# Adaptive-norm block with Fourier mixing, bidirectional gated recurrence and routed experts

A Trainium2 kernel in raw Bass, and a series of changes to it. Each change is traced through the code, then its result is given.

The kernel normalizes and modulates ten 128-row tiles of context and sequence tokens, mixes the sequence tokens through a Fourier path and all ten tiles through a bidirectional gated recurrence over ten steps, projects and normalizes the result, and adds a shared expert and routed experts. SP, ACT, PE, DVE and Pool each run their own program, and one large SBUF tensor, `arena`, is reused phase by phase through fixed column offsets. PE accumulates into eight PSUM banks that ACT and DVE empty. The routed experts run in a dynamic loop of `np_` trips with two blocks each: Pool gathers rows, PE multiplies, ACT and DVE each fill one half of `yB`, and Pool adds `yB` into `acc` by an indirect scatter. All order between engines and DMAs comes from named semaphores whose counts are written out by hand.

## The inputs

The reference program's inputs, by name, type and shape:

~~~text
x: float32 [1, 1024, 1024]
c: float32 [1, 1024]
ctx: float32 [1, 256, 1024]
c_ctx: float32 [1024]
w_ada: float32 [1, 1024, 6144]
b_ada: float32 [1, 6144]
w_in: float32 [1, 1024, 2576]
conv_w: float32 [1, 3, 3, 1024]
conv_b: float32 [1, 1024]
gate_b: float32 [1, 2, 2, 4]
head_g: float32 [1, 512]
w_out: float32 [1, 1024, 1024]
ln1_g: float32 [1, 1024]
ln1_b: float32 [1, 1024]
w_router: float32 [1, 1024, 64]
router_bias: float32 [1, 64]
w_expert_gu: float32 [1, 64, 1024, 512]
w_expert_down: float32 [1, 64, 256, 1024]
w_shared_gu: float32 [1, 1024, 512]
w_shared_down: float32 [1, 256, 1024]
ln2_g: float32 [1, 1024]
ln2_b: float32 [1, 1024]
~~~

## The kernel

This version passes the check below. Parts that the changes do not touch are left out, as marked.

~~~python
from contextlib import ExitStack
import numpy as np
import concourse.bass as bass
from concourse import mybir
P = 128
D = 1024
KT = D // P
SEQ = 1024
CTX = 256
NTC = CTX // P
NTX = SEQ // P
NT = NTC + NTX
HEADS = 4
DH = 128
DM = HEADS * DH
DF = 512
VW = DH + 1
NE = 64
TOPK = 8
DE = 256
ROWS_OUT = SEQ + P
XW = D + NE
MAXB = P
NBUF = 4
WE = KT * 2 * DE + (DE // P) * D
ALPHA = 2.0 ** 0.25
EPS = 1e-5
KSCALE = DH ** -0.5
ROUTED = 2.5
BIG = 1e30
NEV = SEQ // 4 + 1
NOD = SEQ // 4
GW = 66
GH = 18
ALU = mybir.AluOpType
ACT = mybir.ActivationFunctionType
AX = mybir.AxisListType.X
# ... lines 38 to 40 left out
C_ID, C_REV, C_MF, C_MB, C_ONE, C_LT, C_IOTA, C_SEL = (i * P for i in range(8))
C_HALF = C_SEL + 8 * P
C_PADROW = C_HALF + 16
C_TOK = C_PADROW + 1
C_P = C_TOK + 8
C_CD = C_P + 7
C_END = C_CD + 256
# ... lines 48 to 76 left out
def build(nc, a, out):
    ctx = ExitStack()
    with ctx:
        def sb(name, cols, dt=F32, parts=P):
            return ctx.enter_context(nc.sbuf_tensor(name, [parts, cols], dt))
        sems = {}
        def sem(name):
            if name not in sems:
                sems[name] = ctx.enter_context(nc.semaphore(name))
            return sems[name]
        cst = sb("cst", C_END)
        arena = sb("arena", 48188)
        A0, B0, C0, D0 = 0, 10240, 19496, 39996
        def at(o, n):
            return arena[:, o:o + n]
# ... lines 92 to 104 left out
        veps = sb("veps", NT)
        rstd = sb("rstd", NT)
        G = sb("G", NT * 32)
        mprev = sb("mprev", NT + 1)
        COL = sb("COL", NT * 48)
        dgl = sb("dgl", NT * 8)
        DEC = sb("DEC", NT * 8)
        den = sb("den", 4)
        rec = sb("rec", 4)
        rowt = sb("rowt", 512, parts=1)
        idxg = sb("idxg", 2, U32)
        idxs = sb("idxs", 2, U32)
        zrow = sb("zrow", P, parts=8)
        hst = sb("hst", 24)
        hmv = sb("hmv", 16)[:, :].rearrange("p (b h n) -> p b h n", b=2, h=4)
        hveps = sb("hveps", 8)[:, :].rearrange("p (b h) -> p b h", b=2)
        hrstd = sb("hrstd", 8)[:, :].rearrange("p (b h) -> p b h", b=2)
        mvj = sb("mvj", 4)[:, :].rearrange("p (b n) -> p b n", b=2)
        mvk = sb("mvk", 4)[:, :].rearrange("p (b n) -> p b n", b=2)
        psum = ctx.enter_context(nc.psum_tensor("psum", [P, 8 * 512], F32))
        psN = psum[:, 3 * 512:5 * 512]
        psY = psum[:, 5 * 512:7 * 512]
        def bank(i):
            return psum[:, 512 * i:512 * i + 512]
        ada = [at(C0, 8192).rearrange("p (k n) -> p k n", k=8), at(C0 + 8192, 8192).rearrange("p (k n) -> p k n", k=8)]
        piece = [at(D0, 4096).rearrange("p (k n) -> p k n", k=4), at(D0 + 4096, 4096).rearrange("p (k n) -> p k n", k=4)]
        xin = [at(B0 + 1024 * (t % 9), 1024) for t in range(NT)]
        uT = at(A0, 10240).rearrange("p (k n) -> p k n", k=8)
        wf = at(C0 + 16396, 4096).rearrange("p (k n) -> p k n", k=8)
        fT = at(C0, 4096).rearrange("p (c n) -> p c n", c=4)
        EO = at(C0 + 4096, 8192).rearrange("p (s c n) -> p s c n", s=8, c=4)
        CSW = 2 * NEV + 2 * NOD
        CS = at(C0 + 12288, 4 * CSW).rearrange("p (j n) -> p j n", j=4)
        qtmp = at(C0 + 16400, 2 * 260).rearrange("p (b n) -> p b n", b=2)
        mixT = at(D0, 8192).rearrange("p (k n) -> p k n", k=8)
        wqk = at(B0, 8192).rearrange("p (k n) -> p k n", k=8)
        cbuf = [at(D0 + 1188 * i, 1188).rearrange("p (r c) -> p r c", r=GH) for i in range(2)]
        cacc = at(D0 + 2376, 1024).rearrange("p (r c) -> p r c", r=16)
        cbufc = at(D0 + 3400, 258)
        caccc = at(D0 + 3658, 256)
        qkT = at(C0, 8192).rearrange("p (c n) -> p c n", c=8)
        kTc = at(C0 + 8192, 1024).rearrange("p (c n) -> p c n", c=4)
        wvog = at(C0 + 9216, 8320).rearrange("p (k n) -> p k n", k=8)
        V = at(B0, NT * 4 * VW).rearrange("p (t h n) -> p t h n", t=NT, h=4)
        O = at(B0 + NT * 4 * VW, 4096).rearrange("p (t n) -> p t n", t=NTX)
        NR = NT * P
        def row(o):
            return arena[0:8, o:o + NR]
        Ra, Rf, Rl = row(D0), row(D0 + NR), row(D0 + 2 * NR)
        Ri, Rw, Re = (row(C0 + 9216 + i * NR) for i in range(3))
        Rb, Rm = (row(C0 + 17536 + i * NR) for i in range(2))
        Rrev = [row(C0 + 9216 + (3 + i) * NR) for i in range(3)]
        kM = at(A0, 5120).rearrange("p (t n) -> p t n", t=NT)
        H = at(A0 + 5120, 4096).rearrange("p (t n) -> p t n", t=NTX)
        qI = at(A0 + 9216, 1024).rearrange("p (b n) -> p b n", b=2)
        HB = C0 + 9216 + 3 * NR
        Dt = at(HB, 1024).rearrange("p (b n) -> p b n", b=2)
# ... lines 162 to 165 left out
        og = at(HB + 512, 512)
        wout = at(C0, 8192).rearrange("p (k n) -> p k n", k=8)
        x1 = at(A0, 8192).rearrange("p (t n) -> p t n", t=NTX)
        g1B, lg1, lb1 = (at(B0 + i * 1024, 1024) for i in range(3))
        xres = at(B0 + 3072, 2048).rearrange("p (b n) -> p b n", b=2)
        ytmp = at(B0 + 5120, 2048).rearrange("p (b n) -> p b n", b=2)
        tT = at(C0 + 8192, 8192).rearrange("p (k n) -> p k n", k=8)
        lnt = at(C0 + 16384, 2 * 1024).rearrange("p (b n) -> p b n", b=2)
        wr = at(B0, 512).rearrange("p (k n) -> p k n", k=8)
        rbB = at(B0 + 512, 64)
        KB = B0 + 1024
        sc, bs, rp, mk, wt, sl, t512, t512b = (at(KB + i * 512, 512) for i in range(8))
        KC = KB + 8 * 512
# ... lines 179 to 188 left out
        zpad = at(KC + 848, XW)
        oneP = at(C0 + 18432, 256).rearrange("p (b n) -> p b n", b=2)
        oneB = at(C0 + 18688, 256).rearrange("p (b n) -> p b n", b=2)
        Ttmp = at(C0 + 18944, 256).rearrange("p (b n) -> p b n", b=2)
        idxT = sb("idxT", P + 2, U32)
        tbl = sb("tbl", 3 * P, I32, parts=1)
# ... lines 195 to 202 left out
        MB = W0 + NBUF * WE
# ... lines 204 to 210 left out
        t_dram = nc.dram_tensor("t_rows", [ROWS_OUT, XW], F32, kind="Internal").ap()
        acc = nc.dram_tensor("moe_sum", [ROWS_OUT, D], F32, kind="Internal").ap()
        grow = nc.dram_tensor("gate_rows", [2, D], F32, kind="Internal").ap()
        def drows(w, n0, n1):
            return w.rearrange("(p k) n -> p k n", k=8)[:, :, n0:n1]
        def tiles_of(s):
            return (s, NTC - 1 - s) if s < NTC else (s, NTC + NT - 1 - s)
        ABJOBS = [(i, j, cp) for i, j in enumerate((0, 4, 1, 5, 2, 6, 3, 7)) for cp in range(2)]
        QKJOBS = [(c, part) for c in range(8) for part in range(3 if c >= 4 else 2)]
        JOBS = [(s, d, tiles_of(s)[d]) for s in range(NT) for d in range(2)]
        NJ = len(JOBS)
        FIRSTX = 2 * NTC
        PIECES = [(3, 0), (3, 1), (4, 0), (4, 1), (2, 0), (2, 1), (5, 0), (5, 1)]
        XG = [0] * 2 + [1] * 4 + [2] * 4
        GROUPS = [(0, 2), (2, 4), (6, 4)]
        block = ctx.enter_context(nc.Block())
        S = sem
        @block.sync
        def _(sp):
# ... lines 230 to 234 left out
            for m in range(2):
                sp.dma_start(ada[m], drows(a["w_ada"], m * D, (m + 1) * D)).then_inc(S(f"ada_in{m}"), 16)
            for t in range(3, 9):
                sp.dma_start(xin[t], a["toks"][P * t:P * t + P, :]).then_inc(S(f"x_in{XG[t]}"), 16)
            sp.dma_start(wf, drows(a["w_f"], 0, DF)).then_inc(S("wf_in"), 16)
            sp.wait_ge(S("tr_done"), 8)
            sp.dma_start(xin[9], a["toks"][P * 9:P * 10, :]).then_inc(S("x_in2"), 16)
            sp.dma_start(convw[:, :], a["conv_wt"]).then_inc(S("small_in"), 16)
            sp.dma_start(convb[:, :], a["conv_bt"]).then_inc(S("small_in"), 16)
            sp.dma_start(gateb[0:8, :], a["gate_bt"]).then_inc(S("small_in"), 16)
            for i, (m, h) in enumerate(PIECES):
                if i >= 2:
                    sp.wait_ge(S("piece_used"), i - 1)
                sp.dma_start(piece[i % 2], drows(a["w_ada"], m * D, (m + 1) * D)[:, 4 * h:4 * h + 4, :]).then_inc(S(f"piece_in{i % 2}"), 16)
                if i == 2:
                    sp.wait_ge(S("ada_done"), 2)
                    sp.dma_start(CS, a["dft"].rearrange("(j p) n -> p j n", p=P)).then_inc(S("cs_in"), 16)
                if i == 3:
                    sp.wait_ge(S("tr_done"), 24)
                    sp.dma_start(wqk, drows(a["w_qk"], 0, D)).then_inc(S("wqk_in"), 16)
            sp.wait_ge(S("fourier_mm"), 16)
            sp.wait_ge(S("qtmp_used"), 8)
            sp.dma_start(wvog, drows(a["w_vog"], 0, 1040)).then_inc(S("wvog_in"), 16)
            sp.wait_ge(S("N_done"), 16)
            sp.wait_ge(S("h_done"), 16)
            sp.dma_start(wout, a["w_out"].rearrange("(k p) n -> p k n", p=P)).then_inc(S("wout_in"), 16)
            sp.dma_start(hgB, a["head_g"].to_broadcast([P, DM])).then_inc(S("wout_in"), 16)
            sp.wait_ge(S("mix_ready"), NTX)
            sp.wait_ge(S("grow_out"), 64)
            sp.dma_start(g1B, grow[0:1, :].to_broadcast([P, D])).then_inc(S("rows1_in"), 16)
            sp.dma_start(lg1, a["ln1_g"].to_broadcast([P, D])).then_inc(S("rows1_in"), 16)
            sp.dma_start(lb1, a["ln1_b"].to_broadcast([P, D])).then_inc(S("rows1_in"), 16)
            sp.dma_start(ytmp[:, 0], a["b_ada"][0:1, 2 * D:3 * D].to_broadcast([P, D])).then_inc(S("rows1_in"), 16)
            for j in range(NTX):
                if j >= 2:
                    sp.wait_ge(S("res_used"), j - 1)
                sp.dma_start(xres[:, j % 2, :], a["toks"][P * (NTC + j):P * (NTC + j + 1), :]).then_inc(S(f"xres_in{j % 2}"), 16)
                if j >= 1:
                    sp.wait_ge(S("ln_ready"), j)
                    sp.dma_start(t_dram[P * (j - 1):P * j, 0:D], lnt[:, (j - 1) % 2, :]).then_inc(S(f"t_out{(j - 1) % 2}"), 16)
            sp.wait_ge(S("ln_ready"), NTX)
            sp.dma_start(t_dram[P * (NTX - 1):P * NTX, 0:D], lnt[:, (NTX - 1) % 2, :]).then_inc(S(f"t_out{(NTX - 1) % 2}"), 16)
            sp.wait_ge(S("proj_done"), NTX)
            sp.dma_start(wsgu, drows(a["w_shared_gu"], 0, 2 * DE)).then_inc(S("ws_in"), 16)
            sp.dma_start(wsd, a["w_shared_down"].rearrange("(p k) n -> p k n", k=2)).then_inc(S("ws_in"), 16)
            sp.dma_start(wr, drows(a["w_router"], 0, NE)).then_inc(S("wr_in"), 16)
            sp.dma_start(rbB, a["router_bias"].to_broadcast([P, NE])).then_inc(S("wr_in"), 16)
            sp.wait_ge(S("wt_ready"), 1)
            sp.dma_start(t_dram[0:SEQ, D:XW].rearrange("(t p) n -> p t n", p=P), wt.rearrange("p (t n) -> p t n", t=8)).then_inc(S("pad_out"), 16)
            sp.wait_ge(S("zpad_ready"), 1)
            sp.dma_start(t_dram[SEQ:ROWS_OUT, :], zpad).then_inc(S("pad_out"), 16)
            sp.dma_start(acc[SEQ:ROWS_OUT, :], zpad[:, 0:D]).then_inc(S("pad_out"), 16)
            for j in range(NTX):
                sp.wait_ge(S("sy_act"), j + 1)
                sp.wait_ge(S("sy_dve"), j + 1)
                sp.dma_start(acc[P * j:P * j + P, :], yB[:, j % 2, :]).then_inc(S(f"acc_out{j % 2}"), 16)
            for i in range(2):
# ... lines 292 to 317 left out
        def _(pool):
            def rstd_of(var_ready, v, col, done):
                pool.wait_ge(*var_ready)
                pool.tensor_scalar(veps[:, col:col + 1], v, EPS, None, ALU.add).then_inc(S("pool_step"), 1)
                n["p"] += 1
                pool.wait_ge(S("pool_step"), n["p"])
                pool.tensor_tensor(rstd[:, col:col + 1], veps[:, col:col + 1], cst[:, C_HALF:C_HALF + 1], ALU.pow).then_inc(S(done), 1)
            n = {"p": 0}
            pool.wait_ge(S("const_in"), 32)
            for t in range(NT):
                rstd_of((S("mv_ready"), t + 1), mv[:, 2 * t + 1:2 * t + 2], t, "rstd_ready")
            pool.wait_ge(S("piece_used"), 8)
            pool.memset(at(D0, 2376), 0.0).then_inc(S("cbuf_zero"), 1)
            pool.memset(cbufc, 0.0).then_inc(S("cbuf_zero"), 1)
# ... lines 332 to 363 left out
            pool.wait_ge(S("pad_out"), 48)
            pool.sem_inc(S("y_free"), 1)
            def gather(col, p, nth):
                pool.tensor_copy(idxg[:, p:p + 1], idxT[:, col]).then_inc(S("idx_copied"), 1)
                pool.wait_ge(S("idx_copied"), nth)
                pool.sem_inc(S("pool_pass"), 1)
                pool.indirect_dma_start(out=xg[:, p], out_offset=None, in_=t_dram[:, :],
                                        in_offset=bass.IndirectOffsetOnAxis(ap=idxg[:, p:p + 1], axis=0)).then_inc(S(f"gathered{p}"), 16)
# ... lines 372 to 374 left out
            with pool.Fori(0, np_) as i:
                for p in range(2):
                    pool.wait_ge(S("m_hx"), 2 * i + (p + 1))
                    pool.wait_ge(S("m_xt"), 2 * i + (p + 1))
                    gather(bass.ds(2 * i + (p + 2), 1), p, 4 * i + (2 * p + 3))
                    pool.wait_ge(S("scattered"), 32 * i + 16 * p)
                    pool.sem_inc(S("y_free"), 1)
                    pool.tensor_copy(idxs[:, p:p + 1], idxT[:, bass.ds(2 * i + p, 1)]).then_inc(S("idx_copied"), 1)
                    pool.wait_ge(S("idx_copied"), 4 * i + (2 * p + 4))
# ... lines 384 to 386 left out
                    pool.indirect_dma_start(out=acc[:, :], out_offset=bass.IndirectOffsetOnAxis(ap=idxs[:, p:p + 1], axis=0),
                                            in_=yB[:, p], in_offset=None, compute_op=ALU.add).then_inc(S("scattered"), 16)
            pool.wait_ge(S("scattered"), 32 * np_)
            for p in range(2):
                pool.wait_ge(S(f"gathered{p}"), 16 * np_ + 16)
# ... lines 392 to 398 left out
        def _(act):
            def copy(o, i):
                return act.activation(o, i, ACT.Copy)
# ... lines 402 to 404 left out
            for g, (t0, nt) in enumerate(GROUPS):
                for k in range(0, 8, 2):
# ... lines 407 to 409 left out
                    act.activation(uT[:, k, P * t0:P * (t0 + nt)], bank(q % 4)[:, 0:P * nt], ACT.Identity,
                                   scale=modc[:, 16 + 2 * k + w:17 + 2 * k + w], bias=modc[:, 2 * k + w:2 * k + w + 1]).then_inc(S("uT_act"), 1)
            def grow_out(m):
                for h in range(2):
                    act.wait_ge(S("piece_used"), 6 + 2 * m)
                    if 2 * m + h >= 1:
                        act.wait_ge(S("grow_out"), 16 * (2 * m + h))
                    copy(rowt[:, :], bank(6 if h == 0 else 0)[0:1, :]).then_inc(S("grow_put"), 1)
                    act.wait_ge(S("grow_put"), 2 * m + h + 1)
                    act.dma_start(grow[m:m + 1, 512 * h:512 * h + 512], rowt[:, :]).then_inc(S("grow_out"), 16)
            for i in range(8):
                act.wait_ge(S("f_done"), i + 1)
                c, h = i // 2, i % 2
                copy(fT[:, c, 512 * h:512 * h + 512], bank(4 + i % 2)).then_inc(S("f_evac"), 1)
                if i == 5:
                    grow_out(0)
            grow_out(1)
            for q, (idx, j, cp) in enumerate(ABJOBS):
                if idx % 2 == 0:
                    act.wait_ge(S("ab_done"), q + 1)
                    copy(EO[:, j, 2 * cp:2 * cp + 2, :], bank(1 + q % 3).rearrange("p (c n) -> p c n", c=2)).then_inc(S("ab_act"), 1)
            for c in range(4):
                for g, w in ((0, NEV), (1, NOD)):
                    act.wait_ge(S("fourier_mm"), 4 * c + 2 * g + 2)
                    if c:
                        act.wait_ge(S("qtmp_used"), 2 * (c - 1) + g + 1)
                    copy(qtmp[:, g, 0:w], bank((0 if c % 2 else 4) + 2 * g + 1)[:, 0:w]).then_inc(S("qtmp_ready"), 1)
            act.wait_ge(S("cbuf_zero"), 2)
            act.wait_ge(S("small_in"), 48)
            for c in range(9):
                if c < 8:
                    for q, (cc, part) in enumerate(QKJOBS):
                        if cc != c:
                            continue
                        act.wait_ge(S("qk_done"), q + 1)
                        if part == 0 and c >= 2:
                            act.wait_ge(S("conv_done"), c - 1)
                        if part == 2 and c >= 5:
                            act.wait_ge(S("conv_done"), c)
                        if part < 2:
                            copy(cbuf[c % 2][:, 1 + 8 * part:9 + 8 * part, 1:65], bank(q % 4).rearrange("p (r c) -> p r c", r=8)).then_inc(S("cv_evac"), 1)
                        else:
                            copy(cbufc[:, 1:257], bank(q % 4)[:, 0:256]).then_inc(S("cv_evac"), 1)
                if c >= 1:
                    act.wait_ge(S("conv_done"), c)
                    x = c - 1
                    act.activation(qkT[:, x, :], cacc.rearrange("p r c -> p (r c)"), ACT.Silu, bias=convb[:, x:x + 1]).then_inc(S("silu_done"), 1)
                    if x >= 4:
                        act.activation(kTc[:, x - 4, :], caccc, ACT.Silu, bias=convb[:, x:x + 1]).then_inc(S("siluc_done"), 1)
            act.wait_ge(S("rows_evac"), 6)
            act.activation(Rl, Rf, ACT.Abs).then_inc(S("rl_step"), 1)
            act.wait_ge(S("rl_step"), 1)
            act.activation(Rl, Rl, ACT.Exp, scale=-1.0).then_inc(S("rl_step"), 1)
            act.wait_ge(S("rl_step"), 2)
            act.activation(Rl, Rl, ACT.Ln, bias=1.0).then_inc(S("rl_step"), 1)
            for t in range(NT):
                act.wait_ge(S("v_done"), t + 1)
                copy(V[:, t, :, 0:DH], bank(4 + t % 2).rearrange("p (h n) -> p h n", h=4)).then_inc(S("v_evac"), 1)
                if t >= NTC:
                    act.wait_ge(S("o_done"), t - NTC + 1)
                    act.activation(O[:, t - NTC], bank(6), ACT.Tanh, scale=0.5).then_inc(S("o_evac"), 1)
            act.wait_ge(S("wargs_ready"), 3)
            for i, r in enumerate((Rw, Re, Ri)):
                act.activation(r, r, ACT.Exp).then_inc(S("rows_exp"), 1)
            act.wait_ge(S("rows_exp"), 3)
            for r, o in zip((Ra, Rw, Re), Rrev):
                copy(o.rearrange("p (s n) -> p s n", s=NT), r.rearrange("p (s n) -> p s n", s=NT)[:, :, ::-1]).then_inc(S("rows_rev"), 1)
            for t in range(NT):
                act.wait_ge(S("kM_done"), t + 1)
                act.mul(kM[:, t], bank(t % 2), KSCALE).then_inc(S("kM_evac"), 1)
            act.wait_ge(S("cols_ready"), 1)
            for x in range(16):
                s, d, t = JOBS[x + FIRSTX]
                act.wait_ge(S("SD_done"), x + 1)
                if x >= 2:
                    act.wait_ge(S("N_done"), x - 1)
                for h in range(4):
                    c0 = s * 48 + 12 * d + h
                    ins = act.activation(Dt[:, x % 2, P * h:P * h + P], bank(2 if x % 2 == 0 else 5)[:, P * h:P * h + P], ACT.Exp, bias=COL[:, c0:c0 + 1])
# ... lines 489 to 500 left out
            for j in range(NTX):
                act.wait_ge(S("sgu_done"), j + 1)
                act.activation(sg[:, j % 2], bank(3 + j % 2)[:, 0:DE], ACT.Silu).then_inc(S("s_sg"), 1)
                act.wait_ge(S("sht_done"), j + 1)
                copy(hT[:, j % 2], bank(7)[:, 0:2 * P].rearrange("p (k n) -> p k n", k=2)).then_inc(S("s_hT"), 1)
                act.wait_ge(S("sdown_done"), j + 1)
                if j >= 2:
                    act.wait_ge(S(f"acc_out{j % 2}"), 16 * (j // 2))
                copy(yB[:, j % 2, 0:512], bank(5)).then_inc(S("sy_act"), 1)
            def x_evac(p):
                for k in range(4):
                    ins = act.activation(xT[:, p, k], bank(0)[:, P * k:P * k + P], ACT.Identity,
                                         scale=modc[:, 48 + 2 * k:49 + 2 * k], bias=modc[:, 32 + 2 * k:33 + 2 * k])
                ins.then_inc(S("m_xa"), 1)
            act.wait_ge(S("m_xt"), 1)
            x_evac(0)
            act.wait_ge(S("table_ready"), 1)
            np_ = act.value_load(npair[0:1, 0:1], min_val=1, max_val=MAXB // 2)
            with act.Fori(0, np_) as i:
                for p in range(2):
                    b1 = 2 * i + (p + 1)
                    act.wait_ge(S("m_gu"), b1)
                    act.activation(sg[:, p], bank(3 + p)[:, 0:DE], ACT.Silu).then_inc(S("m_sg"), 1)
                    act.wait_ge(S("m_ht"), b1)
                    copy(hT[:, p], bank(7)[:, 0:2 * P].rearrange("p (k n) -> p k n", k=2)).then_inc(S("m_hT"), 1)
                    act.wait_ge(S("m_xt"), 2 * i + (p + 2))
                    x_evac(1 - p)
                    act.wait_ge(S("block_done"), b1)
                    act.wait_ge(S("y_free"), 2 * i + (p + 1))
                    copy(yB[:, p, 0:512], bank(5)).then_inc(S("m_ya"), 1)
        @block.tensor
        def _(pe):
            mm = pe.matmul
            def ada_cols(w, kc, k, rhs, base, start):
                return mm(bank(7)[:, base + 2 * k:base + 2 * k + 2], w[:, kc % w.shape[1], k::8], rhs, start=start, stop=False, skip_group_check=True)
            pe.wait_ge(S("sil_ready"), 1)
            for m in range(2):
                pe.wait_ge(S(f"ada_in{m}"), 16)
                for kc in range(8):
                    for k in range(8):
                        ins = ada_cols(ada[m], kc, k, silc[:, 2 * kc:2 * kc + 2], 16 * m, m == 0 and kc == 0 and k == 0)
                ins.then_inc(S("ada_done"), 1)
            pe.wait_ge(S("const_in"), 32)
            for g, (t0, nt) in enumerate(GROUPS):
                pe.wait_ge(S("xn_ready"), t0 + nt)
                for k in range(8):
                    q = 8 * g + k
                    if q >= 4:
                        pe.wait_ge(S("uT_act") if q % 2 == 0 else S("uT_dve"), (q - 4) // 2 + 1)
                    for i in range(nt):
                        ins = pe.transpose(bank(q % 4)[:, P * i:P * i + P], xin[t0 + i][:, k::8], ident)
                    ins.then_inc(S("tr_done"), 1)
            pe.wait_ge(S("uT_act"), 12)
            pe.wait_ge(S("uT_dve"), 12)
            pe.wait_ge(S("wf_in"), 16)
            pe.wait_ge(S("mod_ready"), 2)
            for i in range(8):
# ... lines 558 to 560 left out
                for k in range(8):
                    ins = mm(bank(4 + i % 2), wf[:, k, P * c:P * c + P], uT[:, k, CTX + 512 * h:CTX + 512 * h + 512], start=(k == 0), stop=(k == 7))
                ins.then_inc(S("f_done"), 1)
                m, ph = PIECES[i]
                pe.wait_ge(S(f"piece_in{i % 2}"), 16 * (i // 2 + 1))
                if m in (3, 4):
                    for kc in range(4 * ph, 4 * ph + 4):
                        for k in range(8):
                            ins = ada_cols(piece[i % 2], kc, k, silc[:, 2 * kc:2 * kc + 2], 16 * (m - 1), m == 3 and kc == 0 and k == 0)
                    ins.then_inc(S("piece_used"), 1)
                else:
                    if (m, ph) == (5, 0):
                        pe.wait_ge(S("grow_put"), 2)
                    for kc in range(4 * ph, 4 * ph + 4):
                        for h2 in range(2):
                            ins = mm(bank(6 if h2 == 0 else 0)[0:1, :], silc[:, 2 * kc:2 * kc + 1], piece[i % 2][:, kc % 4, 512 * h2:512 * h2 + 512],
                                     start=(kc == 0), stop=(kc == 7))
                    ins.then_inc(S("piece_used"), 1)
            pe.wait_ge(S("f_evac"), 8)
            for q, (idx, j, cp) in enumerate(ABJOBS):
# ... lines 581 to 619 left out
            for r, (s0, ns) in enumerate(((0, 4), (4, 4), (8, 2))):
                for gate in range(2):
                    q = 2 * r + gate
                    if q >= 4:
                        pe.wait_ge(S("rows_evac"), q - 3)
                    for i in range(ns):
                        tf, tb = tiles_of(s0 + i)
# ... lines 627 to 643 left out
            pe.wait_ge(S("siluc_done"), 4)
            pe.wait_ge(S("rows_evac"), 6)
            for t in range(NT):
                if t >= 2:
# ... lines 648 to 667 left out
            def rows_of(r, s, d, n=P):
                src = r[:, P * s:P * s + P]
                return src[:, ::-1] if d else src
# ... lines 671 to 684 left out
            def update(q, half, b):
                s, d, t = JOBS[q]
                for i in range(2):
                    h = 2 * half + i
                    ins = mm(bank(b)[:, 256 * i:256 * i + VW], kM[:, t, P * h:P * h + P], vw[:, q % 2, h], start=True, stop=True)
                ins.then_inc(S("U_half"), 1)
                return ins
# ... lines 692 to 785 left out
            def x_transposes(p, landed):
                pe.wait_ge(S(f"gathered{p}"), landed)
                for k in range(8):
                    ins = pe.transpose(bank(k // 4)[:, P * (k % 4):P * (k % 4) + P], xg[:, p, 0:D][:, k::8], ident)
                ins.then_inc(S("m_xt"), 1)
# ... lines 791 to 808 left out
                    for k in range(2):
                        ins = pe.transpose(bank(7)[:, P * k:P * k + P], hx[:, p, k::2], ident)
                    ins.then_inc(S("m_ht"), 1)
                    pe.wait_ge(S("m_hT"), b + 1)
                    pe.wait_ge(S("m_ya"), b)
                    pe.wait_ge(S("m_yb"), b)
                    for h in range(2):
                        for k in range(2):
                            ins = mm(bank(5 + h), hT[:, p, k], arena[:, bass.ds(off + (4096 + 1024 * k + 512 * h), 512)], start=(k == 0), stop=(k == 1))
                    ins.then_inc(S("block_done"), 1)
        @block.vector
        def _(dve):
            n = {"c": 0}
            def link(ins):
                n["c"] += 1
                ins.then_inc(S("dve_step"), 1)
                dve.wait_ge(S("dve_step"), n["c"])
            tt, ts, stt = dve.tensor_tensor, dve.tensor_scalar, dve.scalar_tensor_tensor
            def moments(x, o, done):
                dve.bn_stats(stats[:, 0:6], x[:, 0:512])
                link(dve.bn_stats(stats[:, 6:12], x[:, 512:1024]))
                dve.bn_aggr(o, stats[:, :]).then_inc(S(done), 1)
            def norm(t):
                dve.wait_ge(S(f"x_in{XG[t]}"), 16 * XG.count(XG[t]))
                moments(xin[t], mv[:, 2 * t:2 * t + 2], "mv_ready")
                dve.wait_ge(S("rstd_ready"), t + 1)
                ts(xin[t], xin[t], mv[:, 2 * t:2 * t + 1], rstd[:, t:t + 1], ALU.subtract, ALU.mult).then_inc(S("xn_ready"), 1)
            def modulation(i, m):
                dve.wait_ge(S("ada_done" if i < 2 else "piece_used"), 2 if i < 2 else 4)
                o = modc[:, 16 * i:16 * i + 16].rearrange("p (k w) -> p k w", k=8)
                link(tt(o, bank(7)[:, 16 * i:16 * i + 16].rearrange("p (k w) -> p k w", k=8),
                        bada[:, 8 * m:8 * m + 8].unsqueeze(2).to_broadcast([P, 8, 2]), ALU.add))
                if i % 2:
                    o = modc[:, 16 * i:16 * i + 16]
                    link(ts(o, o, 1.0, None, ALU.add))
                dve.sem_inc(S("mod_ready"), 1)
            def u_evac(g):
                t0, nt = GROUPS[g]
                w = 0 if g else 1
                for k in range(1, 8, 2):
                    dve.wait_ge(S("tr_done"), 8 * g + k + 1)
                    ts(uT[:, k, P * t0:P * (t0 + nt)], bank((8 * g + k) % 4)[:, 0:P * nt], modc[:, 16 + 2 * k + w:17 + 2 * k + w],
                       modc[:, 2 * k + w:2 * k + w + 1], ALU.mult, ALU.add).then_inc(S("uT_dve"), 1)
            norm(0)
            norm(1)
            dve.wait_ge(S("const_in"), 32)
            modulation(0, 0)
            modulation(1, 1)
            u_evac(0)
            for t in range(2, NT):
                norm(t)
            u_evac(1)
            u_evac(2)
            modulation(2, 3)
            modulation(3, 4)
            for q, (idx, j, cp) in enumerate(ABJOBS):
                if idx % 2 == 1:
# ... lines 866 to 912 left out
            for r, (s0, ns) in enumerate(((0, 4), (4, 4), (8, 2))):
                for gate in range(2):
                    q = 2 * r + gate
                    dve.wait_ge(S("rows_mm"), q + 1)
                    ts((Rf if gate else Ra)[:, P * s0:P * (s0 + ns)], bank(q % 4)[0:8, 0:P * ns], gateb[0:8, gate:gate + 1], None, ALU.add).then_inc(S("rows_evac"), 1)
            dve.wait_ge(S("rows_evac"), 6)
            link(dve.memset(mprev[0:8, 0:1], 0.0))
            link(dve.memset(zrow[0:8, :], 0.0))
            dve.wait_ge(S("rl_step"), 3)
            link(stt(Rl, Rf, 0.0, Rl, ALU.min, ALU.subtract))
            for s in range(NT):
                ins = dve.tensor_tensor_scan(Rb[:, P * s:P * s + P], Rl[:, P * s:P * s + P], zrow[0:8, :], 0.0, ALU.add, ALU.add)
            link(ins)
            link(tt(Ra, Ra, Rb, ALU.subtract))
# ... lines 927 to 930 left out
            def v3(r):
                return r.rearrange("p (s n) -> p s n", s=NT)
# ... lines 933 to 1023 left out
            def t3(x):
                return x.rearrange("p (j e) -> p j e", j=8)
            def shared(j):
                dve.wait_ge(S("s_sg"), j + 1)
                tt(hx[:, j % 2], sg[:, j % 2], bank(3 + j % 2)[:, DE:2 * DE], ALU.mult).then_inc(S("s_hx"), 1)
            def shared_y(j):
                dve.wait_ge(S("sdown_done"), j + 1)
                if j >= 2:
                    dve.wait_ge(S(f"acc_out{j % 2}"), 16 * (j // 2))
                dve.tensor_copy(yB[:, j % 2, 512:1024], bank(6)).then_inc(S("sy_dve"), 1)
# ... lines 1034 to 1086 left out
                ts(oneB[:, q % 2], iota, b8[:, q:q + 1], cst[:, C_TOK + j:C_TOK + j + 1], ALU.is_equal, ALU.mult).then_inc(S("onehot_ready"), 1)
            dve.wait_ge(S("onehot_used"), 64)
            pad = cst[:, C_PADROW:C_PADROW + 1]
            link(ts(Ttmp[:, 0], bank(2)[:, 0:P], 0.0, pad, ALU.is_equal, ALU.mult))
            link(tt(Ttmp[:, 1], bank(2)[:, 0:P], Ttmp[:, 0], ALU.add))
            link(ts(idxT[:, 0:P], Ttmp[:, 1], -1.0, None, ALU.add))
            ts(idxT[:, P:P + 2], cst[:, C_PADROW:C_PADROW + 1].to_broadcast([P, 2]), -1.0, None, ALU.add).then_inc(S("idx_ready"), 1)
            dve.wait_ge(S("idx_ready"), 1)
            dve.sem_inc(S("table_ready"), 1)
            for j in range(3, NTX):
                shared(j)
                shared_y(j)
            def x_evac(p):
                for k in range(4, 8):
                    ins = ts(xT[:, p, k], bank(1)[:, P * (k - 4):P * (k - 4) + P], modc[:, 48 + 2 * k:49 + 2 * k], modc[:, 32 + 2 * k:33 + 2 * k], ALU.mult, ALU.add)
                ins.then_inc(S("m_xb"), 1)
            dve.wait_ge(S("m_xt"), 1)
            x_evac(0)
            np_ = dve.value_load(npair[0:1, 0:1], min_val=1, max_val=MAXB // 2)
            with dve.Fori(0, np_) as i:
                for p in range(2):
                    b1 = 2 * i + (p + 1)
                    e = dve.value_load(tbl[0:1, bass.ds(2 * i + p, 1)], min_val=0, max_val=NE - 1)
                    dve.wait_ge(S("m_sg"), b1)
                    stt(hx[:, p], bank(3 + p)[:, DE:2 * DE], xg[:, p, D:XW][:, bass.ds(e, 1)], sg[:, p], ALU.mult, ALU.mult).then_inc(S("m_hx"), 1)
                    dve.wait_ge(S("m_xt"), 2 * i + (p + 2))
                    x_evac(1 - p)
                    dve.wait_ge(S("block_done"), b1)
                    dve.wait_ge(S("y_free"), 2 * i + (p + 1))
                    dve.tensor_copy(yB[:, p, 512:1024], bank(6)).then_inc(S("m_yb"), 1)
            dve.wait_ge(S("rows2_in"), 64)
            link(tt(g2B, g2B, acc_tmp, ALU.add))
            for j in range(NTX + 1):
                if j < NTX:
                    y = acc_in[j]
                    dve.wait_ge(S(f"accin{j // 2}"), 32)
                    link(tt(y, y, g2B, ALU.mult))
                    link(stt(y, x1[:, j], ALPHA, y, ALU.mult, ALU.add))
                    moments(y, mvj[:, j % 2], "o_mv")
                    dve.wait_ge(S("o_rstd"), j + 1)
                    ts(y, y, mvj[:, j % 2, 0:1], rstd[:, j % 2:j % 2 + 1], ALU.subtract, ALU.mult).then_inc(S("o_norm"), 1)
                if j >= 1:
                    dve.wait_ge(S("o_gain"), j)
                    tt(acc_in[j - 1], acc_in[j - 1], lb2, ALU.add).then_inc(S("out_ready"), 1)
def kernel(**inputs):
    import concourse.bacc as bacc
    from concourse.bass_utils import run_bass_kernel_spmd
    def flat(name):
        return np.asarray(inputs[name])
    const, dft = constant_tiles()
    w_in = flat("w_in")[0]
    cc = np.stack([flat("c")[0], flat("c_ctx")], axis=-1).reshape(P, 16)
    gate_b = flat("gate_b")[0]
    arrays = {
        "toks": np.concatenate([flat("ctx")[0], flat("x")[0]], axis=0),
        "cc": cc,
        "const": const,
# ... lines 1144 to 1164 left out
    for name, v in arrays.items():
        v = np.ascontiguousarray(v)
        feed[f"in_{name}"] = v
        aps[name] = nc.dram_tensor(f"in_{name}", v.shape, F32, kind="ExternalInput").ap()
    out = nc.dram_tensor("out_0", (SEQ, D), F32, kind="ExternalOutput").ap()
# ... lines 1170 to 1173 left out
~~~

## The check

Each version is built for the chip and then run in the instruction-level simulator with its race detector on. The run must end, and the outputs must be finite and agree with the reference within bounds. A version can fail by a data race (a PSUM bank conflict among them), a semaphore race, a deadlock, NaN or inf, wrong values, a read of memory that it has not written, or a refusal by the build. The simulator fills memory that was never written with NaN and refuses most reads of bytes that still belong to an earlier tile.

## Change 1, to the kernel above

~~~diff
--- before.py
+++ after.py
@@ -526,7 +526,7 @@
                     act.wait_ge(S("m_xt"), 2 * i + (p + 2))
                     x_evac(1 - p)
                     act.wait_ge(S("block_done"), b1)
-                    act.wait_ge(S("y_free"), 2 * i + (p + 1))
+                    act.wait_ge(S("scattered"), 32 * i + 16 * p)
                     copy(yB[:, p, 0:512], bank(5)).then_inc(S("m_ya"), 1)
         @block.tensor
         def _(pe):
~~~

In the ACT block loop, the wait before the copy into `yB[:, p, 0:512]` is now on `scattered` at `32 * i + 16 * p` instead of on `y_free` at `2 * i + (p + 1)`. Two things are to be checked: whether the first block's copy still follows the `acc_out0` DMA that reads `yB[:, 0]`, and whether `scattered` can reach each awaited count without needing the `m_ya` that follows it.

For block 0 the old wait, at 1, said that Pool had passed `pool.sem_inc(S("y_free"), 1)`; the passing kernel keeps the copy behind the `acc_out0` read that way. The new expression is 0 there and holds nothing. But `def gather` stands below that increment, so every gather is issued after it. PE's `x_transposes` waits for `gathered{p}` before raising `m_xt`, and ACT waits for `m_xt` at 1 before `x_evac(0)`. The copy still follows the same point of Pool's program.

For block b = 2i + p the awaited count is 16b, meaning scatters 0 to b - 1. Pool itself waits for 16b before scatter b, so a later scatter cannot fill the count. Scatter b - 1 reads what ACT closed with its b-th `m_ya`; this copy makes number b + 1. ACT raises `m_ya` `2 * np_` times, and Pool finally needs every scatter landed, so a wait that counts blocks as the others in this loop do cannot ask for the increment after its own block's. Each count is reached. From block 1 on, scatter b - 1 is issued below the `sem_inc` that brings `y_free` to b + 1, so the new wait holds at least what the old one did; from block 2 on it covers scatter b - 2, the previous reader of this buffer.

Verdict: it passes the check.

Result: the version passed the check.

## Change 2, to the kernel above

~~~diff
--- before.py
+++ after.py
@@ -834,7 +834,7 @@
                 dve.wait_ge(S("rstd_ready"), t + 1)
                 ts(xin[t], xin[t], mv[:, 2 * t:2 * t + 1], rstd[:, t:t + 1], ALU.subtract, ALU.mult).then_inc(S("xn_ready"), 1)
             def modulation(i, m):
-                dve.wait_ge(S("ada_done" if i < 2 else "piece_used"), 2 if i < 2 else 4)
+                dve.wait_ge(S("ada_done" if i < 2 else "piece_used"), i + 1 if i < 2 else 4)
                 o = modc[:, 16 * i:16 * i + 16].rearrange("p (k w) -> p k w", k=8)
                 link(tt(o, bank(7)[:, 16 * i:16 * i + 16].rearrange("p (k w) -> p k w", k=8),
                         bada[:, 8 * m:8 * m + 8].unsqueeze(2).to_broadcast([P, 8, 2]), ALU.add))
~~~

The first call of `modulation` now waits for `ada_done` to reach 1 instead of 2, while the second still waits for 2. Two things are to be checked: whether `ada_done` at 1 covers every matmul into columns 0 to 15 of `bank(7)`, and whether the vector engine's read of those columns is kept apart from PE's `ada[1]` matmuls into columns 16 to 31 of that bank.

For m = 0 PE issues 64 matmuls, eight `kc` by eight `k`, each writing two columns at `base + 2 * k` with base 0, so columns 0 to 15. `ins.then_inc(S("ada_done"), 1)` sits on the last one. The Trainium skill (PSUM — Partial Sum Buffer) states that matmuls start and complete in program order, so a count of 1 covers all 64.

After that increment PE waits only for `ada_in1` and issues 64 more matmuls, base 16, into columns 16 to 31 of the same `bank(7)`, on all 128 partitions. DVE comes to `modulation(0, 0)` through `x_in0`, `rstd_ready` and `const_in`, which DMAs and Pool raise. With `ada_done` at 1, its read of `bank(7)[:, 16 * i:16 * i + 16]` is ordered after PE's first 64 matmuls alone, and between them and the second 64 PE waits for nothing from DVE. The same page makes any two engines at once in one bank and quadrant a collision, disjoint columns included: the chip raises an error and the read can return wrong data. The version has a data race in PSUM.

Verdict: it fails with a data race.

Result: the version failed with a data race.

~~~text
PsumBankConflict: PSUM bank conflict (core 0): DVE READ(psum) and the earlier PE WRITE(psum) both use PSUM bank 7, partitions 0-31, and nothing orders them: the earlier instruction is PE instruction #73 and engine DVE is only synchronized with PE instructions through #64. Two engines may not access one 2048-byte PSUM bank within the same 32-partition quadrant at the same time, reads included and whether or not their bytes overlap (here partitions 0-127 on PE and 0-127 on DVE): the bank is one single-ported RAM per partition and the hardware does not arbitrate. On trn2 the NEFF runs to completion and NRT reports TRAINIUM_NC_ERROR_TYPE_PSUM_COLLISION (NRT_EXEC_COMPLETED_WITH_ERR, code 1004), a colliding read can return corrupted data and a colliding Activation or DVE write is mostly dropped; measured for every pairing of a PE write, an Activation read or write and a DVE read or write in one block, clean across quadrants and across banks. Order the two with a semaphore wait, or put them on different banks. (neuron-cc's scheduler fences such pairs, in a pass concourse does not run; Tile serializes the accesses to each PSUM bank.)
[cut]
~~~

## Change 3, to the kernel above

~~~diff
--- before.py
+++ after.py
@@ -1112,7 +1112,7 @@
                     dve.wait_ge(S("m_xt"), 2 * i + (p + 2))
                     x_evac(1 - p)
                     dve.wait_ge(S("block_done"), b1)
-                    dve.wait_ge(S("y_free"), 2 * i + (p + 1))
+                    dve.wait_ge(S("scattered"), 32 * i + 16 * p)
                     dve.tensor_copy(yB[:, p, 512:1024], bank(6)).then_inc(S("m_yb"), 1)
             dve.wait_ge(S("rows2_in"), 64)
             link(tt(g2B, g2B, acc_tmp, ALU.add))
~~~

In the vector engine's block loop, the wait before `yB[:, p, 512:1024]` is written is now on `scattered` at `32 * i + 16 * p` rather than on `y_free` at `2 * i + (p + 1)`. Two things are to be checked: whether each awaited `scattered` count is reachable before the current block's `m_yb`, and whether the write in block 0 is ordered after the `acc_out0` DMA reading `yB[:, 0]`.

Number the blocks b = 2i + p. The new wait asks for 16b, which is scatters 0 to b - 1. Pool issues scatter b - 1 in its pass for block b - 1, after `m_hx` and `m_xt` reach b and `scattered` reaches 16(b - 1). That scatter reads the half DVE closed with its b-th `m_yb`; the copy behind the new wait makes number b + 1. DVE raises `m_yb` `2 * np_` times in all, and Pool's `pool.wait_ge(S("scattered"), 32 * np_)` needs every scatter landed, so a wait that counts blocks as the others in this loop do cannot depend on the increment after its own block's. Each count is reachable. From block 1 on, scatter b - 1 is issued below the `sem_inc` that brings `y_free` to b + 1, so the new wait holds at least what the old one did; from block 2 on, 16b includes scatter b - 2, the last reader of this buffer.

In block 0 the expression is 0 and passes at once. DVE has waited for `m_xt` at 1 before `x_evac(0)`, PE raises `m_xt` after waiting for `gathered{p}`, and every gather stands below `pool.sem_inc(S("y_free"), 1)`. The old condition, `y_free` at 1, said only that Pool had passed that line. The write keeps the same order after the `acc_out0` read.

Verdict: it passes the check.

Result: the version passed the check.
